# A change to a kernel

A Trainium2 kernel in Tile for eight cores. Each change is traced through the code before it is run; then its result is given, and at the end why.

## The inputs

From the reference program:

~~~python
D_MODEL = 1024
BATCH = 1
SEQ = 256
DEPTH = 2
HEAD_DIM = 64
N_MIXERS = 4
N_HEADS = D_MODEL // (N_MIXERS * HEAD_DIM)
W_A = N_HEADS * HEAD_DIM
W_B = N_HEADS * HEAD_DIM
W_C = N_HEADS * HEAD_DIM
W_D = N_HEADS * HEAD_DIM
D_MIX = W_A + W_B + W_C + W_D
IN_COLS = 3 * W_A + 2 * W_B + 3 * W_C + 3 * W_D
MOBA_BLOCK = 256
MOBA_TOPK = 3
MOBA_Q_CHUNK = 32
SGU_CHUNK = 128
CONV_WIDTH = 3
DILATED_PATTERNS = ((128, 1), (512, 4), (2048, 16))
D_FF = 2816
N_EXPERTS = 8
TOP_K = 2
MOE_BLOCK = 256
N_DENSE = (DEPTH + 1) // 2
N_MOE = DEPTH // 2
RMS_EPS = 1e-6
LN_EPS = 1e-5
ATTN_SCALE = HEAD_DIM ** -0.5
kernel_name = 'hybrid_moba_sgu_conv_dilated_moe_block'
_drawn_inputs = setup_float32
def setup_float32(seed: int = 0) -> dict:
    key = jax.random.key(0)
    ks = jax.random.split(key, 18)
    def nrm(k, shape, scale):
        return jax.random.normal(k, shape, jnp.float32) * scale
    return {
        'x': nrm(ks[0], (BATCH, SEQ, D_MODEL), 1.0),
        'g_mix': 1.0 + nrm(ks[1], (DEPTH, D_MODEL), 0.02),
        'w_in': nrm(ks[2], (DEPTH, D_MODEL, IN_COLS), D_MODEL ** -0.5),
        'sgu_ln_g': 1.0 + nrm(ks[3], (DEPTH, W_B), 0.02),
        'sgu_w': nrm(ks[4], (DEPTH, N_HEADS, SGU_CHUNK, SGU_CHUNK), SGU_CHUNK ** -0.5),
        'sgu_b': nrm(ks[5], (DEPTH, N_HEADS, SGU_CHUNK), 0.02),
        'conv_w': nrm(ks[6], (DEPTH, CONV_WIDTH, W_C), CONV_WIDTH ** -0.5),
        'w_out': nrm(ks[7], (DEPTH, D_MIX, D_MODEL), D_MIX ** -0.5),
        'g_ffn': 1.0 + nrm(ks[8], (DEPTH, D_MODEL), 0.02),
        'dense_w_gate': nrm(ks[9], (N_DENSE, D_MODEL, D_FF), D_MODEL ** -0.5),
        'dense_w_up': nrm(ks[10], (N_DENSE, D_MODEL, D_FF), D_MODEL ** -0.5),
        'dense_w_down': nrm(ks[11], (N_DENSE, D_FF, D_MODEL), D_FF ** -0.5),
        'router_w': nrm(ks[12], (N_MOE, D_MODEL, N_EXPERTS), D_MODEL ** -0.5),
        'moe_w_gate': nrm(ks[13], (N_MOE, N_EXPERTS, D_MODEL, D_FF), D_MODEL ** -0.5),
        'moe_w_up': nrm(ks[14], (N_MOE, N_EXPERTS, D_MODEL, D_FF), D_MODEL ** -0.5),
        'moe_w_down': nrm(ks[15], (N_MOE, N_EXPERTS, D_FF, D_MODEL), D_FF ** -0.5),
        'g_final': 1.0 + nrm(ks[16], (D_MODEL,), 0.02),
    }
def setup_float32(seed=0):
    import zlib
    import numpy as np
    out = dict(_drawn_inputs(seed))
    spreads = {}
    factors = {'sgu_ln_g': 3.694, 'sgu_b': 3.52, 'g_final': 2.862}
    for name, (base, spread) in spreads.items():
        noise = np.random.default_rng([zlib.crc32(name.encode()), seed]).standard_normal(out[name].shape)
        drawn = base * np.exp(spread * noise) if base else spread * noise
        out[name] = __import__('jax').numpy.asarray(drawn.astype(out[name].dtype))
    for name, factor in factors.items():
        out[name] = (out[name] * factor).astype(out[name].dtype)
    return out
def setup_inputs():
    return {k: jnp.asarray(v).astype(jnp.bfloat16) for k, v in setup_float32(0).items()}
~~~

## The kernel

This version passes the check below. Parts that the changes do not touch are left out, as marked.

~~~python
import numpy as np
import concourse.bass as bass
from concourse import mybir
BF = mybir.dt.bfloat16
F32 = mybir.dt.float32
I32 = mybir.dt.int32
ACTF = mybir.ActivationFunctionType
ALU = mybir.AluOpType
AX = mybir.AxisListType
ALL = ("core_a", "core_b", "hbm")
CAP = 88
NL = [1.6, 1.9, 6.5, 0.5, 0.5, 3.3, 5.5, 5.0, 3.3]
NEG = -1.0e30
GC1 = 0.044715 ** 0.5
def input_shard_spec():
    return {
        "conv_w": (None, None, ALL),
        "sgu_ln_g": (None, ALL),
        "w_out": (None, None, ALL),
        "dense_w_gate": (None, None, ALL),
        "dense_w_up": (None, None, ALL),
        "dense_w_down": (None, None, ALL),
        "moe_w_gate": (None, ALL, None, None),
        "moe_w_up": (None, ALL, None, None),
        "moe_w_down": (None, ALL, None, None),
    }
def _tables():
# ... lines 28 to 33 left out
    for c in range(8):
        cnt = causal.astype(int) if c < 4 else cnt_d
        b = np.where(cnt > 0, np.log(np.maximum(cnt, 1)), NEG).astype(np.float32)
        per_core[c, :, 0:128] = b[0:128, 0:128]
# ... lines 38 to 41 left out
    def __init__(self, tc, eng):
        self._tc, self._eng = tc, eng
    def __getattr__(self, name):
        f = getattr(self._eng, name)
        if not callable(f):
            return f
        def call(*a, **k):
            r = f(*a, **k)
            if hasattr(r, "ins"):
                self._tc.keep_in_program_order(r)
            return r
        return call
def kernel(tc, ins, outs):
    nc = tc.nc
    V, S, G, T, Y = (InOrder(tc, e) for e in (nc.vector, nc.scalar, nc.gpsimd, nc.tensor, nc.sync))
    GROUP = [list(range(8))]
    t_core = nc.inline_tensor(_tables(), name="tab_core")
    SYNC = mybir.DependencyInfo(mybir.DependencyClass.Sync, mybir.DependencyReason.DATA)
    def after(dma, inst):
        if inst is not None:
            tc.add_manual_dep(dma.ins, inst.ins.name, SYNC, reason="pace")
    with tc.sbuf_pool(name="sb", bufs=1) as sb, tc.psum_pool(name="ps", bufs=1) as ps, \
            tc.sbuf_pool(name="wk", bufs=1) as wk:
        x_tok = sb.tile([128, 2, 1024], BF, name="x_tok", tag="B")
        gr = sb.tile([16, 128], BF, name="gr")
        gr2 = sb.tile([16, 128], BF, name="gr2")
        wi = [sb.tile([128, 8, 352], BF, name=f"wi{l}", tag=f"m{5 + l}") for l in range(2)]
        core = sb.tile([128, 392], F32, name="core")
        bias = core[:, 0:384]
        emask = core[:, 384:392]
        wsg2 = sb.tile([128, 2, 128], BF, name="wsg2")
        bsr = sb.tile([1, 2, 128], BF, name="bsr")
        cw2 = sb.tile([32, 2, 3], BF, name="cw2")
        lngb = sb.tile([128, 2, 32], BF, name="lngb")
        wo_t = sb.tile([128, 2, 8, 128], BF, name="wo", tag="wo")
        wo = [wo_t[:, 0], wo_t[:, 1]]
        xs_tok = sb.tile([128, 2, 128], BF, name="xs_tok", tag="gb")
        rtr = sb.tile([128, 8], BF, name="rtr")
        wgu = sb.tile([128, 2, 8, 352], BF, name="wgu", tag="m1")
        wg, wu = wgu[:, 0], wgu[:, 1]
        wd = sb.tile([128, 8, 3, 128], BF, name="wd", tag="m2")
        mg = sb.tile([128, 8, 2816], BF, name="mg")
        mu = sb.tile([128, 8, 2816], BF, name="mu")
        onesb = sb.tile([128, 512], BF, name="onesb")
        onesf_t = sb.tile([128, 128], F32, name="onesf")
        onesf = onesf_t[:]
        ident = sb.tile([128, 128], BF, name="ident")
        identf_t = sb.tile([128, 128], F32, name="identf")
        identf = identf_t[:]
        tri = sb.tile([128, 128], BF, name="tri")
        triu_t = sb.tile([128, 128], F32, name="triu")
        triu = triu_t[:]
        negh = sb.tile([128, 2], F32, name="negh")
        iot = sb.tile([128, 256], F32, name="iot")
        gallf = sb.tile([128, 4, 8], F32, name="gallf")
        halfr = sb.tile([1, 32], BF, name="halfr")
        resid = sb.tile([128, 256], F32, name="resid0", tag="r0")
        gslf = sb.tile([128, 4], F32, name="gslf")
        rtrf = sb.tile([128, 8], F32, name="rtrf")
        dcw = sb.tile([32, 6, 32], BF, name="dcw")
        lngf = sb.tile([128, 2, 32], F32, name="lngf")
        wT = [sb.tile([128, 128], BF, name=f"wT{l}") for l in range(2)]
        scr = sb.tile([128, 4], F32, name="scr")
        def warm(n):
            pd = ps.tile([128, 512], F32, name="pd", tag="pd")
            for _ in range(n):
                T.matmul(pd[:], onesb[:, 0:128], onesb[:], start=True, stop=True)
        xr = ins["x"][0].rearrange("(t p) d -> p t d", p=128)
        Y.dma_start(out=x_tok[:, 0, :], in_=xr[:, 0, :])
        Y.dma_start(out=gr[0:16, :], in_=ins["g_mix"][:].rearrange("l (t p) -> (l t) p", p=128))
        Y.dma_start(out=x_tok[:, 1, :], in_=xr[:, 1, :])
        pid = Y.partition_id()
        def wi_parts(l, E, p, names, put=None):
            put = put or (lambda us, o, i: E.dma_start(out=o, in_=i))
            w = ins["w_in"][l].rearrange("(t p) d -> p t d", p=128)
            hb = p * 64 + (p // 4) * 1792
            if "v" in names:
                for t in range(0, 8, 4):
                    put(0.22, wi[l][:, t:t + 4, 192:224], w[:, t:t + 4, bass.ds(p * 32 + 1024, 32)])
            if "a" in names:
                for n in (2, 0, 1):
                    put(0.73, wi[l][:, :, n * 64:(n + 1) * 64], w[:, :, bass.ds(hb + n * 256, 64)])
            if "u" in names:
                put(0.45, wi[l][:, :, 224:256], w[:, :, bass.ds(p * 32 + 768, 32)])
                for n in range(3):
                    put(0.45, wi[l][:, :, 256 + 32 * n:288 + 32 * n],
                        w[:, :, bass.ds(p * 32 + 1280 + 256 * n, 32)])
        def load_wo(l, put=lambda us, o, i: Y.dma_start(out=o, in_=i)):
            w = ins["w_out"][l]
            put(0.36, wo[l][0:64, 0:4, :], w[0:256].rearrange("(r p) c -> p r c", p=64))
            put(0.36, wo[l][0:64, 4:8, :], w[768:1024].rearrange("(r p) c -> p r c", p=64))
            put(0.36, wo[l][64:96, :, :], w[256:512].rearrange("(r p) c -> p r c", p=32))
            put(0.36, wo[l][96:128, :, :], w[512:768].rearrange("(r p) c -> p r c", p=32))
        wi_parts(0, Y, pid, "au")
        Y.dma_start(out=core[:], in_=t_core[bass.ds(pid, 1)].rearrange("o p f -> p (o f)"))
        Y.dma_start(out=xs_tok[:], in_=xr[:, :, bass.ds(pid * 128, 128)])
        load_wo(0)
        for w_, nm in ((wg, "dense_w_gate"), (wu, "dense_w_up")):
            for k in range(0, 8, 2):
                Y.dma_start(out=w_[:, k:k + 2, :], in_=ins[nm][0].rearrange("(t p) d -> p t d", p=128)[:, k:k + 2, :])
        dwn = ins["dense_w_down"][0].rearrange("(R q) c -> R q c", R=8)
        mgs = ins["moe_w_gate"][0, 0].rearrange("(t p) f -> p t f", p=128)
        mus = ins["moe_w_up"][0, 0].rearrange("(t p) f -> p t f", p=128)
        mds = ins["moe_w_down"][0, 0].rearrange("(i p) c -> p i c", p=128)
        queue = []
        def later(us, out, in_):
            queue.append((us, out, in_))
        for R in range(0, 8, 4):
            later(0.8, wd[:, R:R + 4, 0:2, :].rearrange("p R j c -> p R (j c)"),
                  dwn[R:R + 4, 0:256, :].rearrange("R (p j) c -> p R (j c)", j=2))
        for R in range(0, 8, 4):
            later(0.55, wd[0:96, R:R + 4, 2, :], dwn[R:R + 4, 256:352, :].rearrange("R p c -> p R c"))
        wi_parts(1, None, pid, "vau", later)
        load_wo(1, later)
        for a in range(0, 2816, 704):
            for k in range(8):
                for (o, i) in ((mg, mgs), (mu, mus)):
                    later(0.55, o[:, k, a:a + 704], i[:, k, a:a + 704])
        def pump(us, inst=None):
            first = True
            while queue and us > 0:
                t, o, i = queue.pop(0)
                us -= t
                d = Y.dma_start(out=o, in_=i)
                if first:
                    after(d, inst)
                first = False
        pump(NL[0])
        V.memset(onesb[:], 1.0)
        G.affine_select(out=ident[:], in_=onesb[:, 0:128], pattern=[[-1, 128]], compare_op=ALU.is_equal, fill=0.0, base=0, channel_multiplier=1)
        V.memset(onesf, 1.0)
        gpid = G.partition_id()
        wi_parts(0, G, gpid, "v")
        G.affine_select(out=identf_t[:], in_=onesf, pattern=[[-1, 128]], compare_op=ALU.is_equal, fill=0.0, base=0, channel_multiplier=1)
# ... lines 176 to 178 left out
        G.dma_start(out=lngb[:], in_=ins["sgu_ln_g"][:].unsqueeze(0).broadcast_to([128, 2, 32]))
# ... lines 180 to 183 left out
        ss0 = wk.tile([128, 2], F32, name="ss0")
        junk = sb.tile([128, 1024], BF, name="junk", tag="A")
        junk2 = sb.tile([128, 1024], BF, name="junk2", tag="m0")
        pgr = ps.tile([128, 32], BF, name="pgr", tag="p2")
        xT0 = sb.tile([128, 8, 256], BF, name="xT0", tag="m3")
        px = [ps.tile([128, 4, 256], BF, name=f"px{q}", tag=f"p{q}") for q in range(2)]
        def xtrans(t):
            for k in range(8):
                T.transpose(px[k // 4][:, k % 4, t * 128:(t + 1) * 128], x_tok[:, t, k * 128:(k + 1) * 128], ident[:])
        S.activation(junk[:], x_tok[:, 0, :], ACTF.Square, scale=1.0 / 32.0, accum_out=ss0[:, 0:1])
        xtrans(0)
        T.transpose(pgr[:, 0:16], gr[0:16, :], ident[0:16, 0:16])
        xtrans(1)
        warm(3)
        V.tensor_copy(gallf[:, 0:2].rearrange("p a b -> p (a b)"), pgr[:, 0:16])
        V.tensor_tensor_reduce(junk2[:], x_tok[:, 1, :], x_tok[:, 1, :], 1.0 / 1024.0, 0.0, ALU.mult, ALU.add, ss0[:, 1:2])
        rstd0 = wk.tile([128, 2], F32, name="rstd")
        V.tensor_scalar(rstd0[:], ss0[:], 1e-6, None, ALU.add)
        G.tensor_tensor(rstd0[:], rstd0[:], negh[:], ALU.pow)
        for k in range(8):
            if k % 4 < 2:
                S.activation(xT0[:, k, :], px[k // 4][:, k % 4, :], ACTF.Copy, scale=gallf[:, 0, k:k + 1])
            else:
                V.tensor_scalar(xT0[:, k, :], px[k // 4][:, k % 4, :], gallf[:, 0, k:k + 1], None, ALU.mult)
        G.dma_start(out=wsg2[:], in_=ins["sgu_w"][:, bass.ds(gpid // 2, 1)].rearrange("l o p f -> p (l o) f"))
        G.dma_start(out=gr2[:], in_=ins["g_ffn"][:].rearrange("l (t p) -> (l t) p", p=128))
        G.dma_start(out=bsr[:], in_=ins["sgu_b"][:, bass.ds(gpid // 2, 1), :].rearrange("l o f -> o l f"))
        G.affine_select(out=triu_t[:], in_=onesf, pattern=[[1, 128]], compare_op=ALU.is_ge, fill=0.0, base=0, channel_multiplier=-1)
        gb = [None]
        def late_loads():
            gb[0] = sb.tile([128, 2, 128], BF, name="gb", tag="gb")
            G.dma_start(out=gb[0][:, 0, :], in_=ins["g_ffn"][1:2, bass.ds(gpid * 128, 128)].broadcast_to([128, 128]))
            G.dma_start(out=gb[0][:, 1, :], in_=ins["g_final"][bass.ds(gpid * 128, 128)].unsqueeze(0).broadcast_to([128, 128]))
            G.dma_start(out=rtr[:], in_=ins["router_w"][0, bass.ds(gpid * 128, 128), :])
            G.affine_select(out=tri[:], in_=onesb[:, 0:128], pattern=[[1, 128]], compare_op=ALU.is_gt, fill=0.0, base=0, channel_multiplier=-1)
            G.iota(iot[:], [[1, 256]], base=0, channel_multiplier=0, allow_small_or_imprecise_dtypes=True)
        def consts_mixer():
            V.tensor_tensor(dcw[:], ident[0:32, 0:32].unsqueeze(1).broadcast_to([32, 6, 32]),
                            cw2[:].rearrange("p l k -> p (l k)").unsqueeze(2).broadcast_to([32, 6, 32]), ALU.mult)
            V.tensor_scalar(lngf[:], lngb[:], 0.25, None, ALU.mult)
        def consts_w():
            pt = ps.tile([128, 2, 128], BF, name="ptr", tag="prb")
            for l in range(2):
                T.transpose(pt[:, l, :], wsg2[:, l, :], ident[:])
            return pt
        def consts_resid():
            pg2 = ps.tile([128, 16], BF, name="pg2", tag="p5")
            T.transpose(pg2[:], gr2[:], ident[0:16, 0:16])
            V.tensor_copy(gallf[:, 2:4].rearrange("p a b -> p (a b)"), pg2[:])
            gm = wk.tile([128, 4, 8], F32, name="gm")
            G.tensor_tensor(gm[:], gallf[:], emask.unsqueeze(1).broadcast_to([128, 4, 8]), ALU.mult)
            V.tensor_reduce(gslf[:], gm[:], axis=AX.X, op=ALU.add)
            pt = ps.tile([128, 256], BF, name="ptr2", tag="p3")
            for t in range(2):
                T.transpose(pt[:, t * 128:(t + 1) * 128], xs_tok[:, t, :], ident[:])
            S.copy(resid[:], pt[:])
        rst = [sb.tile([128, 8, 4], F32, name=f"rst{l}") for l in range(2)]
        ry = [sb.tile([128, 8, 256], BF, name="ry0", tag="A"), sb.tile([128, 8, 256], BF, name="ry1")]
        rx = [sb.tile([128, 8, 256], BF, name="rx0", tag="B"), sb.tile([128, 8, 256], BF, name="rx1")]
        rss = [sb.tile([128, 8, 2], F32, name=f"rss{n}") for n in range(2)]
        ract = sb.tile([128, 3, 8, 256], BF, name="ract", tag="m0")
        rxt = sb.tile([128, 8, 2, 128], BF, name="rxt")
        rlg = sb.tile([128, 8, 18], F32, name="rlg")
        rfs = sb.tile([128, 8, 2], F32, name="rfs")
        rdm = sb.tile([128, 8, 4], F32, name="rdm")
        rfin = sb.tile([128, 8, 2, 128], BF, name="rfin")
        bufs = [rdm, rfin, *rst, *ry, *rx, *rss, ract, rxt, rlg, rfs]
        NS = 2 + 2 + 2 + 2 + 3 + 2 + 3 + 2 + 1
        with tc.collective(replica_groups=GROUP, shared_outs=[b[:] for b in bufs], sems=NS) as cc:
            sems = list(cc.sems)
            def gather(dst, src):
                s = sems.pop(0)
                inc = cc.remote_dma_broadcast_einops(dst, src, remote_sem=s, repeat="R p f -> S p R f")
                cc.wait_inc(s, inc, acquire=[dst])
            def bcast(r):
                dg = wk.tile([128, 2, 128], F32, name="dg")
                pb = ps.tile([128, 256], F32, name="prb", tag="prb")
                for t in range(2):
                    V.tensor_scalar(dg[:, t, :], identf, r[:, t:t + 1], None, ALU.mult)
                    T.matmul(pb[:, t * 128:(t + 1) * 128], onesf, dg[:, t, :], start=True, stop=True)
                return pb
            def send_x(n, psum, resid_in, gcol, resid_out, rg, nload):
                xg = wk.tile([128, 256], BF, name="xg")
                i = V.scalar_tensor_tensor(xg[:], psum[:], gslf[:, gcol:gcol + 1], rg[:], ALU.mult, ALU.add)
                gather(rx[n][:], xg[:])
                V.tensor_tensor(resid_out[:], psum[:], resid_in[:], ALU.add)
                sq = wk.tile([128, 256], BF, name="sq")
                S.activation(sq[:], resid_out[:], ACTF.Square)
                pss = ps.tile([128, 2], F32, name="pss", tag="p0")
                for t in range(2):
                    T.matmul(pss[:, t:t + 1], sq[:, t * 128:(t + 1) * 128], onesb[:, 0:1], start=True, stop=True)
                ss = wk.tile([128, 2], F32, name="ss")
                i = V.tensor_scalar(ss[:], pss[:], 1.0 / 1024.0, 0.125e-6, ALU.mult, ALU.add)
                gather(rss[n][:], ss[:])
                pump(nload, i)
            def scaled_resid(r, gcol):
                rg = wk.tile([128, 256], F32, name="rg", tag="rg")
                V.tensor_scalar(rg[:], r[:], gslf[:, gcol:gcol + 1], None, ALU.mult)
                return rg
            def recv_rstd(n):
                s = wk.tile([128, 2], F32, name="ssr")
                V.tensor_reduce(s[:], rss[n][:].rearrange("p R t -> p t R"), axis=AX.X, op=ALU.add)
                r = wk.tile([128, 2], F32, name="rstd")
                G.tensor_tensor(r[:], s[:], negh[:], ALU.pow)
                return r
            def z_matmuls(l, xT):
                W = wi[l]
                ptk = ps.tile([128, 2, 96], F32, name="ptk", tag="p2")
                for t in range(2):
                    for k in range(8):
                        T.matmul(ptk[:, t, :], xT[:, k, t * 128:(t + 1) * 128], W[:, k, 128:224], start=k == 0, stop=k == 7)
                pqk = ps.tile([128, 256], F32, name="pqk", tag="p3")
                for k in range(8):
                    T.matmul(pqk[:], W[:, k, 0:128], xT[:, k, :], start=k == 0, stop=k == 7)
                return ptk, pqk
            def z2_matmuls(l, xT):
                pz2 = ps.tile([128, 256], F32, name="pz2", tag="p4")
                for k in range(8):
                    T.matmul(pz2[:], wi[l][:, k, 224:352], xT[:, k, :], start=k == 0, stop=k == 7)
                return pz2
            def mixer(l, xT, ptk, pqk, rstd, nload, nmid):
                rb = bcast(rstd)
                pz2 = z2_matmuls(l, xT)
                zv = wk.tile([128, 2, 32], F32, name="zv")
                qv = wk.tile([128, 2, 32], F32, name="qv")
                vB = wk.tile([128, 2, 32], F32, name="vB")
                st = wk.tile([128, 4], F32, name="st")
                jk = wk.tile([128, 32], F32, name="jk")
                kT = wk.tile([64, 256], BF, name="kT")
                qT = wk.tile([64, 256], BF, name="qT")
# ... lines 314 to 327 left out
                psc = ps.tile([128, 384], F32, name="psc", tag="p5")
# ... lines 329 to 336 left out
                z2 = wk.tile([128, 256], F32, name="z2")
                V.tensor_tensor(z2[:], pz2[:], rbs[:], ALU.mult)
                uq = wk.tile([128, 256], F32, name="uq")
                S.activation(uq[0:32, :], z2[0:32, :], ACTF.Square, scale=GC1)
                sc = wk.tile([128, 384], F32, name="sc", tag="u4")
                nm = wk.tile([128, 2], F32, name="nm")
                pr = wk.tile([128, 384], BF, name="pr")
                zz = wk.tile([128, 2], F32, name="zz")
                dz = wk.tile([128, 2, 128], BF, name="dz")
                rz = wk.tile([128, 2], F32, name="rz")
                vA = wk.tile([128, 2, 64], BF, name="vA")
# ... lines 348 to 354 left out
                zc = wk.tile([32, 258], BF, name="zc")
# ... lines 356 to 361 left out
                sm = wk.tile([128, 4], F32, name="sm")
                V.tensor_reduce(sm[:], rst[l][:].rearrange("p R t -> p t R"), axis=AX.X, op=ALU.add)
                va = wk.tile([128, 2], F32, name="va")
                V.scalar_tensor_tensor(va[:], sm[:, 0:2], -1.0 / 262144.0, sm[:, 0:2], ALU.mult, ALU.mult)
                V.scalar_tensor_tensor(va[:], sm[:, 2:4], 1.0 / 1024.0, va[:], ALU.mult, ALU.add)
                rs = wk.tile([128, 2], F32, name="rs")
                G.tensor_tensor(rs[:], va[:], negh[:], ALU.pow)
                mean = wk.tile([128, 2], F32, name="mean")
# ... lines 370 to 373 left out
                pyy = ps.tile([128, 256], F32, name="pyy", tag="p1")
# ... lines 375 to 377 left out
                ppt = ps.tile([128, 384], F32, name="ppt", tag="p0")
# ... lines 379 to 381 left out
                pT = wk.tile([128, 384], BF, name="pT")
                S.copy(pT[:], ppt[:])
                yT = wk.tile([128, 256], BF, name="yT")
# ... lines 385 to 387 left out
                vn = wk.tile([128, 2, 32], BF, name="vn")
                for t in range(2):
                    V.scalar_tensor_tensor(vn[:, t, :], vB[:, t, :], mean[:, t:t + 1], lngf[:, l, :], ALU.subtract, ALU.mult)
                ws = wk.tile([128, 2, 128], BF, name="ws")
# ... lines 392 to 396 left out
                gu = wk.tile([128, 256], F32, name="gu")
                V.scalar_tensor_tensor(gu[64:96, :], uq[0:32, :], 1.0, z2[0:32, :], ALU.add, ALU.mult)
                psv = ps.tile([128, 256], F32, name="psv", tag="p2")
# ... lines 400 to 405 left out
                gather(ry[l][:], yT[:])
                pump(nload, i)
            rbs = sb.tile([128, 256], F32, name="rbs")
            z0 = z_matmuls(0, xT0)
            mixer(0, xT0, *z0, rstd0, NL[1], 0)
            consts_resid()
            late_loads()
            rg0 = scaled_resid(resid, 2)
            S.activation(scr[:, 1:2], scr[:, 1:2], ACTF.Silu)
            warm(7)
            px1 = ps.tile([128, 256], F32, name="px1", tag="p2")
            for R in range(8):
                T.matmul(px1[:], wo[0][:, R, :], ry[0][:, R, :], start=R == 0, stop=R == 7)
            resid1 = sb.tile([128, 256], F32, name="resid1", tag="r1")
            send_x(0, px1, resid, 2, resid1, rg0, NL[2])
            warm(8)
            def ffn_mm(j, p):
                m = 128 if j < 2 else 96
                pgu = ps.tile([128, 2, 256], F32, name="pgu", tag=p)
                for n, w in enumerate((wg, wu)):
                    for k in range(8):
                        lw = w[:, k, j:256:2] if j < 2 else w[:, k, 256:352]
                        T.matmul(pgu[0:m, n, :], lw, rx[0][:, k, :], start=k == 0, stop=k == 7)
                return pgu
            rstd1 = recv_rstd(0)
            pgus = [ffn_mm(0, "p3")]
            rb1 = bcast(rstd1)
            for j in range(1, 3):
                pgus.append(ffn_mm(j, f"p{3 + j}"))
            S.copy(rbs[:], rb1[:])
            last = None
            for j in range(3):
                m = 128 if j < 2 else 96
                pgu = pgus[j]
                gs = wk.tile([128, 2, 256], F32, name="gs", tag="u1")
                V.tensor_tensor(gs[0:m, 0, :], pgu[0:m, 0, :], rbs[0:m], ALU.mult)
                sl = wk.tile([128, 256], F32, name="sl", tag="u3", bufs=2)
                S.activation(sl[0:m], gs[0:m, 0, :], ACTF.Silu)
                V.tensor_tensor(gs[0:m, 1, :], pgu[0:m, 1, :], rbs[0:m], ALU.mult)
                at = wk.tile([128, 256], BF, name="at", bufs=2)
                last = V.tensor_tensor(at[0:m], sl[0:m], gs[0:m, 1, :], ALU.mult)
                gather(ract[0:m, j, :, :], at[0:m, :])
                pump(NL[3 + j], last)
            rg1 = scaled_resid(resid1, 1)
            S.activation(scr[:, 2:3], scr[:, 2:3], ACTF.Exp)
            gbf = sb.tile([128, 2, 128], F32, name="gbf")
            G.tensor_copy(gbf[:], gb[0][:])
            G.tensor_copy(rtrf[:], rtr[:])
            G.tensor_scalar(rtrf[:], rtrf[:], gslf[:, 3:4], None, ALU.mult)
            warm(4)
            px2 = ps.tile([128, 256], F32, name="px2", tag="p2")
            n = 0
            for j in range(3):
                m = 128 if j < 2 else 96
                for R in range(8):
                    T.matmul(px2[:], wd[0:m, R, j, :], ract[0:m, j, R, :], start=n == 0, stop=n == 23)
                    n += 1
                if j < 2:
                    warm(4)
            resid2 = sb.tile([128, 256], F32, name="resid2", tag="r0")
            send_x(1, px2, resid1, 1, resid2, rg1, NL[6])
            res2t = sb.tile([128, 2, 128], F32, name="res2t", tag="r2")
            prt = ps.tile([128, 256], F32, name="prt", tag="p1")
            for t in range(2):
                T.transpose(prt[:, t * 128:(t + 1) * 128], resid2[:, t * 128:(t + 1) * 128], identf)
            S.copy(res2t[:].rearrange("p t c -> p (t c)"), prt[:])
            warm(8)
            rstd2 = recv_rstd(1)
            z1 = z_matmuls(1, rx[1])
            mixer(1, rx[1], *z1, rstd2, NL[8], NL[7])
            warm(7)
            px3T = ps.tile([128, 256], F32, name="px3T", tag="p3")
            for R in range(8):
                T.matmul(px3T[:], wo[1][:, R, :], ry[1][:, R, :], start=R == 0, stop=R == 7)
            px3 = ps.tile([128, 2, 128], F32, name="px3", tag="p2")
            def px3_mm(t):
                for R in range(8):
                    T.matmul(px3[:, t, :], ry[1][:, R, t * 128:(t + 1) * 128], wo[1][:, R, :], start=R == 0, stop=R == 7)
            px3_mm(0)
            x3T = wk.tile([128, 256], F32, name="x3T", tag="rg")
            V.tensor_tensor(x3T[:], px3T[:], resid2[:], ALU.add)
            sq3 = wk.tile([128, 256], BF, name="sq")
            S.activation(sq3[:], x3T[:], ACTF.Square)
            plg = ps.tile([128, 18], F32, name="plg", tag="p0")
            for t in range(2):
                T.matmul(plg[:, t * 8:(t + 1) * 8], x3T[:, t * 128:(t + 1) * 128], rtrf[:], start=True, stop=True)
            for t in range(2):
                T.matmul(plg[:, 16 + t:17 + t], sq3[:, t * 128:(t + 1) * 128], onesb[:, 0:1], start=True, stop=True)
            px3_mm(1)
            lgs = wk.tile([128, 18], F32, name="lgs")
            V.tensor_copy(lgs[:, 0:16], plg[:, 0:16])
            i = V.tensor_scalar(lgs[:, 16:18], plg[:, 16:18], 1.0 / 1024.0, 0.125e-6, ALU.mult, ALU.add)
            gather(rlg[:], lgs[:])
            pump(1e9, i)
            x3 = sb.tile([128, 2, 128], F32, name="x3", tag="r1")
            V.tensor_tensor(x3[:], px3[:], res2t[:], ALU.add)
            xg3 = sb.tile([128, 2, 128], BF, name="xg3")
            i = V.tensor_tensor(xg3[:], x3[:], gbf[:, 0, :].unsqueeze(1).broadcast_to([128, 2, 128]), ALU.mult)
            gather(rxt[:].rearrange("p R t c -> p R (t c)"), xg3[:].rearrange("p t c -> p (t c)"))
            MD = [(0, 2, "m5"), (2, 4, "m3"), (4, 7, "m2"), (7, 12, "m1"), (12, 18, "m0"), (18, 20, "m6"), (20, 22, "A")]
            md = {}
            for (a, b, tg) in MD:
                t_ = sb.tile([128, b - a, 1024], BF, name=f"md{a}", tag=tg)
                for f in range(a, b):
                    md[f] = t_[:, f - a, :]
                if a < 20:
                    for f in range(a, b):
                        Y.dma_start(out=md[f], in_=mds[:, f, :])
                else:
                    for h in range(0, 1024, 512):
                        Y.dma_start(out=t_[:, :, h:h + 512], in_=mds[:, a:b, h:h + 512])
            warm(7)
            lsum = wk.tile([128, 18], F32, name="lsum")
            V.tensor_reduce(lsum[:], rlg[:].rearrange("p R t -> p t R"), axis=AX.X, op=ALU.add)
            rstd3 = wk.tile([128, 2], F32, name="rstd3")
            G.tensor_tensor(rstd3[:], lsum[:, 16:18], negh[:], ALU.pow)
            m8 = wk.tile([128, 2, 8], F32, name="m8")
            sel8 = wk.tile([128, 2, 8], BF, name="sel8")
            dd = wk.tile([128, 2, 9], F32, name="dd")
            so = wk.tile([128, 2], F32, name="so")
            jk8 = wk.tile([128, 8], F32, name="jk8")
# ... lines 527 to 530 left out
            prk = ps.tile([128, 3, 8], F32, name="prk", tag="p5")
# ... lines 532 to 537 left out
            ro = wk.tile([128, 2], F32, name="ro")
# ... lines 539 to 543 left out
            def take(s0, m):
                P = wk.tile([128, 2, m], BF, name="P" if m == CAP else "Po")
                for t in range(2):
                    V.tensor_scalar(P[:, t, :], iot[:, s0:s0 + m], ro[:, t:t + 1], so[:, t:t + 1], ALU.is_equal, ALU.mult)
                hg = wk.tile([128, 8, m], BF, name="hg" if m == CAP else "hgo", tag="u4" if m == CAP else "hgo")
                nb = 4 if m == CAP else 2
                for q in range(8 // nb):
                    ph = ps.tile([128, nb, m], F32, name="ph", tag=f"p{q % 2}")
# ... lines 552 to 560 left out
            rank = sb.tile([128, 2, 8], F32, name="rank")
            V.tensor_copy(rank[:], prk[:, 0:2, :])
            cnt_f = wk.tile([128, 1], F32, name="cnt_f")
            V.tensor_reduce(cnt_f[:], prk[:, 2, :], axis=AX.X, op=ALU.max)
            cnt_i = wk.tile([128, 1], I32, name="cnt_i")
# ... lines 566 to 571 left out
            den = wk.tile([128, 2], F32, name="den")
            V.tensor_scalar(den[:], dd[:, :, 8], 1.0, None, ALU.add)
            V.reciprocal(den[:], den[:])
            gate = sb.tile([128, 2, 8], F32, name="gate")
            for t in range(2):
                V.scalar_tensor_tensor(gate[:, t, :], dd[:, t, 0:8], den[:, t:t + 1], sel8[:, t, :], ALU.mult, ALU.mult)
            SC = sb.tile([CAP, 8, 256], BF, name="SC", tag="B")
            def scatter_cols(s0, m, R):
                pgr_ = wk.tile([128, 2, 128], BF, name="PG", bufs=4)
                for t in range(2):
                    V.tensor_scalar(pgr_[:, t, 0:m], iot[:, s0:s0 + m], rank[:, t, R:R + 1], gate[:, t, R:R + 1],
                                    ALU.is_equal, ALU.mult)
                return pgr_
            def scatter_trans(q, pgs, m):
                pt = ps.tile([m, 4, 256], BF, name="pgt", tag="prb")
                for r in range(4):
                    for t in range(2):
                        T.transpose(pt[:, r, t * 128:(t + 1) * 128], pgs[r][:, t, 0:m], ident[:])
                return pt
            FG = [(0, 4), (4, 8), (8, 12), (12, 16), (16, 20), (20, 22)]
            def exchange(dst, src):
                s = sems.pop(0)
                inc = cc.remote_dma_broadcast_einops(dst, src, remote_sem=s, rearrange="R p S f -> S p R f")
                cc.wait_inc(s, inc, acquire=[dst])
            def combine(pm, parts):
                for t in range(2):
                    n = 0
                    for (sc_, d) in parts:
                        for R in range(8):
                            i = T.matmul(pm[:, t, :], sc_[:, R, t * 128:(t + 1) * 128], d[:, R, :], start=n == 0,
                                     stop=n == 8 * len(parts) - 1)
                            n += 1
                return i
            act = wk.tile([128, 22, CAP], BF, name="act", tag="u1")
            pgs = []
            for fi, (a, b) in enumerate(FG):
                nt = b - a
                pg = ps.tile([128, 4, CAP], F32, name="pg", tag=f"p{2 + 2 * (fi % 2)}")
                pu = ps.tile([128, 4, CAP], F32, name="pu", tag=f"p{3 + 2 * (fi % 2)}")
# ... lines 611 to 615 left out
                sg = wk.tile([128, 4, CAP], F32, name="sg", tag="u3", bufs=2)
# ... lines 617 to 627 left out
            py = [ps.tile([128, 4, CAP], F32, name=f"py{h}", tag=f"p{h}") for h in range(2)]
            def down(f, h):
                for c in range(4):
                    T.matmul(py[h][:, c, :], md[f][:, (4 * h + c) * 128:(4 * h + c + 1) * 128], act[:, f, :],
                             start=f == 0 and c == 0, stop=f == 21 and c == 3)
# ... lines 633 to 637 left out
            ysl = wk.tile([128, 8, CAP], BF, name="ysl", tag="u4")
            pyt = [ps.tile([CAP, 4, 128], BF, name=f"pyt{h}", tag=f"p{2 + h}") for h in range(2)]
            yv = wk.tile([CAP, 8, 128], BF, name="yv")
# ... lines 641 to 653 left out
            pm0 = ps.tile([128, 2, 128], F32, name="pm", tag="pd")
            last = combine(pm0, [(SC, dst0)])
            SL = 256 - CAP
            slots = [(CAP, 128), (CAP + 128, SL - 128)]
            lds, (cnt,) = nc.values_load_multi_w_load_instructions(cnt_i[0:1, 0:1], min_val=0, max_val=256)
            for ld in lds:
                if ld.ins.engine == last.ins.engine:
                    tc.add_manual_dep(ld.ins, last.ins.name,
                                      mybir.DependencyInfo(mybir.DependencyClass.NoSync, mybir.DependencyReason.DATA),
                                      reason="order")
            with tc.If(cnt > CAP):
                hgo = take(CAP, SL)
                pyo = [[ps.tile([m, 512], F32, name=f"pyo{n}{h}", tag=("p0", "p1", "p4", "p5")[2 * n + h]) for h in range(2)]
                       for n, (_, m) in enumerate(slots)]
                for f in range(22):
                    pg = ps.tile([128, SL], F32, name="pgo", tag="p2")
                    pu = ps.tile([128, SL], F32, name="puo", tag="p3")
# ... lines 671 to 673 left out
                    sgo = wk.tile([128, SL], F32, name="sgo", tag="rg")
                    S.activation(sgo[:], pg[:], ACTF.Silu)
                    ao = wk.tile([128, SL], BF, name="ao")
# ... lines 677 to 681 left out
                pmo = ps.tile([128, 2, 128], F32, name="pmo", tag="p2")
                parts = []
                for n, (a, m) in enumerate(slots):
                    yo = wk.tile([128, 8, 128], BF, name="yo", tag="yv")
# ... lines 686 to 689 left out
                    sco = (wk if n else sb).tile([128, 8, 256], BF, name="sco", tag="u1" if n else "wo")
# ... lines 691 to 697 left out
            x4 = sb.tile([128, 2, 128], F32, name="x4", tag="r2")
            V.tensor_tensor(x4[:], pm0[:], x3[:], ALU.add)
            x4g = sb.tile([128, 2, 128], BF, name="x4g")
            fs = wk.tile([128, 2], F32, name="fs")
            jk3 = wk.tile([128, 128], F32, name="jk3")
            jk4 = wk.tile([128, 128], F32, name="jk4")
# ... lines 704 to 708 left out
            fsum = wk.tile([128, 2], F32, name="fsum")
            V.tensor_reduce(fsum[:], rfs[:].rearrange("p R t -> p t R"), axis=AX.X, op=ALU.add)
            V.tensor_scalar(fsum[:], fsum[:], 1e-6, None, ALU.add)
            rf = wk.tile([128, 2], F32, name="rf")
            G.tensor_tensor(rf[:], fsum[:], negh[:], ALU.pow)
            ot = sb.tile([128, 2, 8, 128], BF, name="ot", tag="B")
# ... lines 715 to 721 left out
~~~

## The check

Each version is built for the chip and then run in the instruction-level simulator with its race detector on. The run must end, and the outputs must be finite and agree with the reference within bounds. A version can fail by a data race, a semaphore race, a deadlock, NaN or inf, wrong values, a read of memory that it has not written, or a refusal by the build. The simulator fills memory that was never written with NaN and refuses most reads of bytes that still belong to an earlier tile. Tile gives a tile its slot at its first write; tiles of one tag take their slots in the order in which the code first writes them, while other ready work may be reordered; a deadlock over slots is found when the kernel is built. The race detector takes semaphore waits and drains, with what follows from them, as order. Queue order serves between TensorE's matmuls and transposes, except in the row-tile case below; on another engine it does not order a compute instruction's write after an earlier compute instruction's read, whatever the distance. It also counts as data races, when nothing orders them, two engines on one PSUM bank and 32-partition quadrant, reads included; two matmuls from different row tiles of one tiling mode into one bank and quadrant; and two Pool instructions in which different Q7 cores both read or both write the same 16 partitions, the cores being counted from each operand's start partition. A wait on an engine's compute instruction covers its earlier compute instructions. Most reads of SBUF or PSUM bytes last written under another tensor's name are refused, padding included.

## Change 1, to the kernel above

~~~diff
--- before.py
+++ after.py
@@ -9,7 +9,7 @@
 AX = mybir.AxisListType
 ALL = ("core_a", "core_b", "hbm")
 CAP = 88
-NL = [1.6, 1.9, 6.5, 0.5, 0.5, 3.3, 5.5, 5.0, 3.3]
+NL = [1.6, 1.9, 4.5, 1.6, 1.6, 2.2, 5.5, 5.0, 3.3]
 NEG = -1.0e30
 GC1 = 0.044715 ** 0.5
 def input_shard_spec():
@@ -19,7 +19,7 @@
         "w_out": (None, None, ALL),
         "dense_w_gate": (None, None, ALL),
         "dense_w_up": (None, None, ALL),
-        "dense_w_down": (None, None, ALL),
+        "dense_w_down": (None, ALL, None),
         "moe_w_gate": (None, ALL, None, None),
         "moe_w_up": (None, ALL, None, None),
         "moe_w_down": (None, ALL, None, None),
@@ -75,11 +75,11 @@
         lngb = sb.tile([128, 2, 32], BF, name="lngb")
         wo_t = sb.tile([128, 2, 8, 128], BF, name="wo", tag="wo")
         wo = [wo_t[:, 0], wo_t[:, 1]]
-        xs_tok = sb.tile([128, 2, 128], BF, name="xs_tok", tag="gb")
+        grow = sb.tile([1, 2, 128], BF, name="grow")
         rtr = sb.tile([128, 8], BF, name="rtr")
         wgu = sb.tile([128, 2, 8, 352], BF, name="wgu", tag="m1")
         wg, wu = wgu[:, 0], wgu[:, 1]
-        wd = sb.tile([128, 8, 3, 128], BF, name="wd", tag="m2")
+        wd = sb.tile([128, 3, 1024], BF, name="wd", tag="m2")
         mg = sb.tile([128, 8, 2816], BF, name="mg")
         mu = sb.tile([128, 8, 2816], BF, name="mu")
         onesb = sb.tile([128, 512], BF, name="onesb")
@@ -111,6 +111,7 @@
         Y.dma_start(out=gr[0:16, :], in_=ins["g_mix"][:].rearrange("l (t p) -> (l t) p", p=128))
         Y.dma_start(out=x_tok[:, 1, :], in_=xr[:, 1, :])
         pid = Y.partition_id()
+        tpid = T.partition_id()
         def wi_parts(l, E, p, names, put=None):
             put = put or (lambda us, o, i: E.dma_start(out=o, in_=i))
             w = ins["w_in"][l].rearrange("(t p) d -> p t d", p=128)
@@ -134,23 +135,19 @@
             put(0.36, wo[l][96:128, :, :], w[512:768].rearrange("(r p) c -> p r c", p=32))
         wi_parts(0, Y, pid, "au")
         Y.dma_start(out=core[:], in_=t_core[bass.ds(pid, 1)].rearrange("o p f -> p (o f)"))
-        Y.dma_start(out=xs_tok[:], in_=xr[:, :, bass.ds(pid * 128, 128)])
         load_wo(0)
         for w_, nm in ((wg, "dense_w_gate"), (wu, "dense_w_up")):
             for k in range(0, 8, 2):
                 Y.dma_start(out=w_[:, k:k + 2, :], in_=ins[nm][0].rearrange("(t p) d -> p t d", p=128)[:, k:k + 2, :])
-        dwn = ins["dense_w_down"][0].rearrange("(R q) c -> R q c", R=8)
         mgs = ins["moe_w_gate"][0, 0].rearrange("(t p) f -> p t f", p=128)
         mus = ins["moe_w_up"][0, 0].rearrange("(t p) f -> p t f", p=128)
         mds = ins["moe_w_down"][0, 0].rearrange("(i p) c -> p i c", p=128)
         queue = []
         def later(us, out, in_):
             queue.append((us, out, in_))
-        for R in range(0, 8, 4):
-            later(0.8, wd[:, R:R + 4, 0:2, :].rearrange("p R j c -> p R (j c)"),
-                  dwn[R:R + 4, 0:256, :].rearrange("R (p j) c -> p R (j c)", j=2))
-        for R in range(0, 8, 4):
-            later(0.55, wd[0:96, R:R + 4, 2, :], dwn[R:R + 4, 256:352, :].rearrange("R p c -> p R c"))
+        for j in range(3):
+            m = 128 if j < 2 else 96
+            later(0.8, wd[0:m, j, :], ins["dense_w_down"][0][j * 128:j * 128 + m, :])
         wi_parts(1, None, pid, "vau", later)
         load_wo(1, later)
         for a in range(0, 2816, 704):
@@ -209,11 +206,9 @@
         G.dma_start(out=gr2[:], in_=ins["g_ffn"][:].rearrange("l (t p) -> (l t) p", p=128))
         G.dma_start(out=bsr[:], in_=ins["sgu_b"][:, bass.ds(gpid // 2, 1), :].rearrange("l o f -> o l f"))
         G.affine_select(out=triu_t[:], in_=onesf, pattern=[[1, 128]], compare_op=ALU.is_ge, fill=0.0, base=0, channel_multiplier=-1)
-        gb = [None]
         def late_loads():
-            gb[0] = sb.tile([128, 2, 128], BF, name="gb", tag="gb")
-            G.dma_start(out=gb[0][:, 0, :], in_=ins["g_ffn"][1:2, bass.ds(gpid * 128, 128)].broadcast_to([128, 128]))
-            G.dma_start(out=gb[0][:, 1, :], in_=ins["g_final"][bass.ds(gpid * 128, 128)].unsqueeze(0).broadcast_to([128, 128]))
+            G.dma_start(out=grow[:, 0, :], in_=ins["g_ffn"][1:2, bass.ds(gpid * 128, 128)])
+            G.dma_start(out=grow[:, 1, :], in_=ins["g_final"][bass.ds(gpid * 128, 128)].unsqueeze(0))
             G.dma_start(out=rtr[:], in_=ins["router_w"][0, bass.ds(gpid * 128, 128), :])
             G.affine_select(out=tri[:], in_=onesb[:, 0:128], pattern=[[1, 128]], compare_op=ALU.is_gt, fill=0.0, base=0, channel_multiplier=-1)
             G.iota(iot[:], [[1, 256]], base=0, channel_multiplier=0, allow_small_or_imprecise_dtypes=True)
@@ -235,20 +230,20 @@
             V.tensor_reduce(gslf[:], gm[:], axis=AX.X, op=ALU.add)
             pt = ps.tile([128, 256], BF, name="ptr2", tag="p3")
             for t in range(2):
-                T.transpose(pt[:, t * 128:(t + 1) * 128], xs_tok[:, t, :], ident[:])
+                T.transpose(pt[:, t * 128:(t + 1) * 128], x_tok[:, t, bass.ds(tpid * 128, 128)], ident[:])
             S.copy(resid[:], pt[:])
         rst = [sb.tile([128, 8, 4], F32, name=f"rst{l}") for l in range(2)]
         ry = [sb.tile([128, 8, 256], BF, name="ry0", tag="A"), sb.tile([128, 8, 256], BF, name="ry1")]
         rx = [sb.tile([128, 8, 256], BF, name="rx0", tag="B"), sb.tile([128, 8, 256], BF, name="rx1")]
         rss = [sb.tile([128, 8, 2], F32, name=f"rss{n}") for n in range(2)]
-        ract = sb.tile([128, 3, 8, 256], BF, name="ract", tag="m0")
+        rpart = sb.tile([128, 8, 256], BF, name="rpart", tag="m0")
         rxt = sb.tile([128, 8, 2, 128], BF, name="rxt")
         rlg = sb.tile([128, 8, 18], F32, name="rlg")
         rfs = sb.tile([128, 8, 2], F32, name="rfs")
         rdm = sb.tile([128, 8, 4], F32, name="rdm")
         rfin = sb.tile([128, 8, 2, 128], BF, name="rfin")
-        bufs = [rdm, rfin, *rst, *ry, *rx, *rss, ract, rxt, rlg, rfs]
-        NS = 2 + 2 + 2 + 2 + 3 + 2 + 3 + 2 + 1
+        bufs = [rdm, rfin, *rst, *ry, *rx, *rss, rpart, rxt, rlg, rfs]
+        NS = 2 + 2 + 2 + 2 + 1 + 2 + 3 + 2 + 1
         with tc.collective(replica_groups=GROUP, shared_outs=[b[:] for b in bufs], sems=NS) as cc:
             sems = list(cc.sems)
             def gather(dst, src):
@@ -269,6 +264,7 @@
                 V.tensor_tensor(resid_out[:], psum[:], resid_in[:], ALU.add)
                 sq = wk.tile([128, 256], BF, name="sq")
                 S.activation(sq[:], resid_out[:], ACTF.Square)
+                warm(3)
                 pss = ps.tile([128, 2], F32, name="pss", tag="p0")
                 for t in range(2):
                     T.matmul(pss[:, t:t + 1], sq[:, t * 128:(t + 1) * 128], onesb[:, 0:1], start=True, stop=True)
@@ -418,50 +414,66 @@
                 T.matmul(px1[:], wo[0][:, R, :], ry[0][:, R, :], start=R == 0, stop=R == 7)
             resid1 = sb.tile([128, 256], F32, name="resid1", tag="r1")
             send_x(0, px1, resid, 2, resid1, rg0, NL[2])
-            warm(8)
+            warm(2)
             def ffn_mm(j, p):
                 m = 128 if j < 2 else 96
                 pgu = ps.tile([128, 2, 256], F32, name="pgu", tag=p)
                 for n, w in enumerate((wg, wu)):
                     for k in range(8):
-                        lw = w[:, k, j:256:2] if j < 2 else w[:, k, 256:352]
-                        T.matmul(pgu[0:m, n, :], lw, rx[0][:, k, :], start=k == 0, stop=k == 7)
+                        T.matmul(pgu[0:m, n, :], w[:, k, j * 128:j * 128 + m], rx[0][:, k, :], start=k == 0, stop=k == 7)
                 return pgu
-            rstd1 = recv_rstd(0)
-            pgus = [ffn_mm(0, "p3")]
-            rb1 = bcast(rstd1)
-            for j in range(1, 3):
-                pgus.append(ffn_mm(j, f"p{3 + j}"))
-            S.copy(rbs[:], rb1[:])
-            last = None
-            for j in range(3):
+            def ffn_act(j, pgu):
                 m = 128 if j < 2 else 96
-                pgu = pgus[j]
                 gs = wk.tile([128, 2, 256], F32, name="gs", tag="u1")
                 V.tensor_tensor(gs[0:m, 0, :], pgu[0:m, 0, :], rbs[0:m], ALU.mult)
                 sl = wk.tile([128, 256], F32, name="sl", tag="u3", bufs=2)
                 S.activation(sl[0:m], gs[0:m, 0, :], ACTF.Silu)
                 V.tensor_tensor(gs[0:m, 1, :], pgu[0:m, 1, :], rbs[0:m], ALU.mult)
                 at = wk.tile([128, 256], BF, name="at", bufs=2)
-                last = V.tensor_tensor(at[0:m], sl[0:m], gs[0:m, 1, :], ALU.mult)
-                gather(ract[0:m, j, :, :], at[0:m, :])
-                pump(NL[3 + j], last)
+                i = V.tensor_tensor(at[0:m], sl[0:m], gs[0:m, 1, :], ALU.mult)
+                return at, i
+            def ffn_down(j, at):
+                m = 128 if j < 2 else 96
+                for c in range(8):
+                    T.matmul(pac[c // 2][:, c % 2, :], wd[0:m, j, c * 128:(c + 1) * 128], at[0:m, :],
+                             start=j == 0 and c % 2 == 0, stop=j == 2 and c % 2 == 1)
+            rstd1 = recv_rstd(0)
+            pg0 = ffn_mm(0, "p3")
+            rb1 = bcast(rstd1)
+            pg1 = ffn_mm(1, "p4")
+            S.copy(rbs[:], rb1[:])
+            pac = [ps.tile([128, 2, 256], F32, name=f"pac{n}", tag=("p0", "p1", "p2", "pd")[n]) for n in range(4)]
+            a0, i = ffn_act(0, pg0)
+            pump(NL[3], i)
+            ffn_down(0, a0)
+            pg2 = ffn_mm(2, "p5")
+            a1, i = ffn_act(1, pg1)
+            ffn_down(1, a1)
+            a2, i = ffn_act(2, pg2)
+            pump(NL[4], i)
+            ffn_down(2, a2)
+            fpart = sb.tile([128, 8, 256], BF, name="fpart", tag="A")
+            S.activation(scr[:, 2:3], scr[:, 2:3], ACTF.Exp)
+            for n in range(4):
+                if n % 2:
+                    i = V.tensor_copy(fpart[:, 2 * n:2 * n + 2, :], pac[n][:])
+                else:
+                    S.copy(fpart[:, 2 * n:2 * n + 2, :], pac[n][:])
+            s_ = sems.pop(0)
+            inc = cc.remote_dma_broadcast_einops(rpart[:], fpart[:], remote_sem=s_, rearrange="R p S f -> S p R f")
+            cc.wait_inc(s_, inc, acquire=[rpart[:]])
+            pump(NL[5], i)
             rg1 = scaled_resid(resid1, 1)
-            S.activation(scr[:, 2:3], scr[:, 2:3], ACTF.Exp)
             gbf = sb.tile([128, 2, 128], F32, name="gbf")
-            G.tensor_copy(gbf[:], gb[0][:])
+            pgb = ps.tile([128, 256], F32, name="pgb", tag="p3")
+            T.matmul(pgb[:], onesb[0:1, 0:128], grow[:].rearrange("o a b -> o (a b)"), start=True, stop=True)
+            S.copy(gbf[:].rearrange("p a b -> p (a b)"), pgb[:])
             G.tensor_copy(rtrf[:], rtr[:])
             G.tensor_scalar(rtrf[:], rtrf[:], gslf[:, 3:4], None, ALU.mult)
-            warm(4)
+            warm(6)
             px2 = ps.tile([128, 256], F32, name="px2", tag="p2")
-            n = 0
-            for j in range(3):
-                m = 128 if j < 2 else 96
-                for R in range(8):
-                    T.matmul(px2[:], wd[0:m, R, j, :], ract[0:m, j, R, :], start=n == 0, stop=n == 23)
-                    n += 1
-                if j < 2:
-                    warm(4)
+            for R in range(8):
+                T.matmul(px2[:], ident[:], rpart[:, R, :], start=R == 0, stop=R == 7)
             resid2 = sb.tile([128, 256], F32, name="resid2", tag="r0")
             send_x(1, px2, resid1, 1, resid2, rg1, NL[6])
             res2t = sb.tile([128, 2, 128], F32, name="res2t", tag="r2")
@@ -469,7 +481,7 @@
             for t in range(2):
                 T.transpose(prt[:, t * 128:(t + 1) * 128], resid2[:, t * 128:(t + 1) * 128], identf)
             S.copy(res2t[:].rearrange("p t c -> p (t c)"), prt[:])
-            warm(8)
+            warm(3)
             rstd2 = recv_rstd(1)
             z1 = z_matmuls(1, rx[1])
             mixer(1, rx[1], *z1, rstd2, NL[8], NL[7])
~~~

### Trace

1. The hunks in order.
- `NL` changes the pump budgets.
- `dense_w_down` is sharded on rows.
- `xs_tok` (tag gb) goes and `grow` [1,2,128] comes.
- `wd` becomes [128,3,1024], tag m2.
- `tpid` is added on the tensor queue.
- The `wd` loads become three DMAs.
- `gb` loads become `grow` loads.
- `consts_resid` transposes a slice of `x_tok` (tag B).
- `ract` becomes `rpart` (tag m0), and `NS` loses 2.
- `send_x` gains `warm(3)`.
- The FFN holds partial sums in `pac` (p0, p1, p2, pd), sends `fpart` (tag A), and adds eight parts into `px2`.
- `gbf` comes from a matmul into p3; warm counts change.

2. Pacing. Does `NL` lose a load? `pump(1e9, i)` still empties the queue, and `pump` only orders DMAs. `NL[3]`, `NL[4]` and `NL[5]` are each used once. Closed.

3. Shapes of the down weights. 2816/8 = 352 rows per core. j=0 takes rows 0:128, j=1 takes 128:256, j=2 takes 256:352 with m=96. `wd` is 3*1024*2 = 6144 B, as was 8*3*128*2. Gate columns were `j:256:2`, matching the old `(p j)` row order; now `j * 128:j * 128 + m` matches rows j*128+p. Rows 96..127 at j=2 are neither loaded nor read, since both operands use `0:m`. Closed by those slices.

4. PSUM in `ffn_down`. Each `pac[n]` is 2*256*4 = 2048 B, one bank. At j=0, c=0 has start and clears the bank's bits; c=1 has no start, finds its columns clear and overwrites. At j=1 all add. At j=2 only 96 rows contract, but the output still has M=128, so every quadrant is covered. c=7 writes `pac[3][:, 1, :]`. Disjoint columns with one `first_mm` per bank is the form the Trainium skill's PSUM page allows. Closed.

5. Do banks collide or cycle? `pss` (p0) is read by `V.tensor_scalar` in `send_x`; `px1` (p2) by V there too; `pyy` (p1) belongs to the mixer. The warm tile in pd has no later reader, and no `warm` is called between `pac` and its copies. `pg0`, `pg1`, `pg2` use p3, p4, p5 and `rb1` uses prb. `pg2` matmuls sit between down groups but in another bank. `warm(6)` comes after the pac copies and can wait for them. `pgb` takes p3 after `ffn_act(0, pg0)`. No wait runs backwards here.

6. SBUF rings in the FFN. `at` has two buffers; `a2` needs `a0` read by `ffn_down(0, a0)`, which precedes `ffn_mm(2)` in the tensor order. `gs` (u1) has one buffer: its last reader for j=0 is the V multiply, before the next V write. Closed.

7. Exchange. `fpart[:, S, :]` holds output chunk S: n=0 gives 0,1 and n=3 gives 6,7. `rearrange="R p S f -> S p R f"` sends chunk S to core S at slot R, the form `exchange` uses. Identity matmuls sum R=0..7 in fp32. bf16 rounding of the parts is small. `fpart` takes tag A after `ry0`, whose last reads are the `px1` matmuls, and `md20` takes A later. Semaphores: three gathers become one exchange, so 3 -> 1 in `NS` agrees.

8. `grow` and `gbf`. Both halves are loaded in `late_loads` before the matmul. K=1 with `onesb[0:1, 0:128]` spreads the row over 128 partitions; both operands start at partition 0. `S.copy` fills all 256 columns. `pgb` is 1 KiB. Closed.

9. `xs_tok` is gone. Does `x_tok[:, t, bass.ds(tpid * 128, 128)]` give the same data? `xs_tok` held columns pid*128..+128 of both token halves; `x_tok` holds 1024 columns, and the last core reads 896:1024. The offset register is on the tensor queue, the engine that issues the transpose. Values are right if the bytes still belong to `x_tok`.

10. Do they? `x_tok` is `tag="B"` in a pool of `bufs=1`. `rx[0]` is `name="rx0", tag="B"`, also 4096 B, so the two occupy the same bytes. Formerly the last readers of `x_tok` were `xtrans(0)`, `xtrans(1)`, the Square and `tensor_tensor_reduce`, all written before `with tc.collective(... shared_outs=[b[:] for b in bufs], sems=NS)`. Now two transposes read it in `consts_resid()`, called after `mixer(0, ...)`, inside the collective.

11. When does `rx0` need its slot? `shared_outs` names `rx0` at the collective's entry, since peers must know where they may write and this core must have given up the bytes before it signals ready. If the claim were only at `gather(rx[n][:], xg[:])`, it would follow `consts_resid()` and pass. The printed calls carry no per-gather ready from the receiver: `gather` pops one semaphore, sends and waits. A peer can send its `xg` once it has all of `ry[0]`, and this core sends its `yT` before `consts_resid()`. So without a claim at entry nothing in the calls would protect `x_tok` from a peer. The entry is thus the place where `rx0` is taken.

12. Follow that claim. Slot B is freed by `x_tok`'s release, which depends on all its accessors, now including the two late transposes. `T` is an `InOrder` queue: those transposes stand behind the mixer's matmuls. The mixer uses `rst[0]`: `V.tensor_reduce(sm[:], rst[l][:]...)`, feeding `mean`, `vn` and the SGU matmuls into `psv`. `rst[0]` arrives only through the collective. Chain: entry waits for slot B; slot B waits for the transposes; they wait for mixer matmuls; these wait for `rst[0]`; that waits for the entry. This is a cycle, found over slots when the kernel is built. The mixer's `rst` send is in an omitted line, but its reduction is printed.

13. Do other shared tiles repeat the fault? `ry0` (A) follows `junk`, and `rpart` (m0) follows `junk2`; both are finished before the entry. `rx1`, `ry1`, `rxt` and `rfin` have their own slots. Only tag B has a former tenant read after the entry.

14. Weighing. The FFN rewrite, banks, semaphores and `grow` close. The moved read of `x_tok` is the fault: a slot cycle between `x_tok` and `rx0`. A race with a peer's write would be the second form if the entry took no slot, and a pass the third if readiness were signalled per gather. The forecast is a deadlock over tag B, reported at build.

Verdict before the run: it deadlocks (chance of passing: 22 in 100).

### Result

The version deadlocked.

~~~text
concourse.bass_interp.DeadlockException: Deadlock detected!
Tile rx0_237 (needed by I-248, InstRemoteDMABroadcastHostgenTriggerAnt from kernel.py::247) is waiting for a slot of tag 'B' of pool 'sb' (bufs=1); all of that tag's slots are held by x_tok_103.
If the tiles on a line above must be live at the same time, raise bufs= for their tag or give some of them another tag.
Core 0, ins I-309, InstRemoteDMABroadcastHostgenTriggerAnt from kernel.py::251 deadlocked waiting for instruction I-248, InstRemoteDMABroadcastHostgenTriggerAnt from kernel.py::247 to complete in instruction I-309
Core 0, ins I-310, InstRemoteWaitInc from kernel.py::252 deadlocked waiting for instruction I-309, InstRemoteDMABroadcastHostgenTriggerAnt from kernel.py::251 to complete in instruction I-310
Core 0, ins I-310, InstRemoteWaitInc from kernel.py::252 deadlocked waiting for instruction I-248, InstRemoteDMABroadcastHostgenTriggerAnt from kernel.py::247 to start in instruction I-310
Core 0, ins I-346, InstMemset from kernel.py::49 deadlocked waiting for instruction I-310, InstRemoteWaitInc from kernel.py::252 to start in instruction I-346
Core 0, ins I-353, InstTensorReduce from kernel.py::49 deadlocked waiting for instruction I-310, InstRemoteWaitInc from kernel.py::252 to complete in instruction I-353
Core 0, ins I-355, InstTensorScalarPtr from kernel.py::49 deadlocked waiting for instruction I-353, InstTensorReduce from kernel.py::49 to complete in instruction I-355
Core 0, ins I-356, InstTensorScalarPtr from kernel.py::49 deadlocked waiting for instruction I-355, InstTensorScalarPtr from kernel.py::49 to complete in instruction I-356
~~~

## Trying a fix

Step 12 found this cycle. I-248 at line 247 is the collective's entry, which needs `rx0` in tag B, held by `x_tok`; the first `gather`, I-309, waits for I-248, and the wait I-310 waits for both. Moving the `x_tok` transposes ahead of the entry frees the slot.

~~~diff
--- before.py
+++ after.py
@@ -207,4 +207,8 @@
         G.dma_start(out=bsr[:], in_=ins["sgu_b"][:, bass.ds(gpid // 2, 1), :].rearrange("l o f -> o l f"))
         G.affine_select(out=triu_t[:], in_=onesf, pattern=[[1, 128]], compare_op=ALU.is_ge, fill=0.0, base=0, channel_multiplier=-1)
+        pxs = ps.tile([128, 256], BF, name="ptr2", tag="p3")
+        for t in range(2):
+            T.transpose(pxs[:, t * 128:(t + 1) * 128], x_tok[:, t, bass.ds(tpid * 128, 128)], ident[:])
+        S.copy(resid[:], pxs[:])
         def late_loads():
             G.dma_start(out=grow[:, 0, :], in_=ins["g_ffn"][1:2, bass.ds(gpid * 128, 128)])
@@ -229,8 +233,4 @@
             G.tensor_tensor(gm[:], gallf[:], emask.unsqueeze(1).broadcast_to([128, 4, 8]), ALU.mult)
             V.tensor_reduce(gslf[:], gm[:], axis=AX.X, op=ALU.add)
-            pt = ps.tile([128, 256], BF, name="ptr2", tag="p3")
-            for t in range(2):
-                T.transpose(pt[:, t * 128:(t + 1) * 128], x_tok[:, t, bass.ds(tpid * 128, 128)], ident[:])
-            S.copy(resid[:], pt[:])
         rst = [sb.tile([128, 8, 4], F32, name=f"rst{l}") for l in range(2)]
         ry = [sb.tile([128, 8, 256], BF, name="ry0", tag="A"), sb.tile([128, 8, 256], BF, name="ry1")]
~~~

Every reader of `x_tok` now precedes the collective and needs only the token loads, `ident` and the core number, so slot B can be released. Bank p3 goes to `ptr2` before `pqk`, and `resid` keeps r0 until `resid2`; no space is added. The remaining risk is what the deadlock hid: the register offset on the tensor queue, the `pac` banks and the reuse of tag A by `fpart`. Each recounts cleanly, so a pass is likelier. Chance of passing: 80 in 100.

The patched version passed the check.

The run confirms that the cycle over tag `B` is gone and that nothing it hid fails the check; the patched version was not run on a chip. That I-309 is "the first `gather`" rests on a left-out line of the mixer. The patch cures the fault and keeps the direct slice of `x_tok`. It gives up the late place of the residual's transposes: `pqk` now takes bank p3 after their copy. No other printed place needs mending.

## Why change 1 failed

In this build a tile named in `shared_outs` needs its slot at the collective's entry, so every read of that slot's earlier tile must be able to finish without data from the collective. The code alone does not state when the claim falls; the run's message does. Before the change `xs_tok`, with tag `gb`, served the late transposes, and the printed reads of `x_tok` all came before the entry.

On a chip. The build stops while the instructions are being ordered, so no program exists and nothing reaches a chip.

The trace in hindsight. Steps 10 to 12 decided it. One detail of step 11 is false: `gather` does not itself wait, since `cc.wait_inc` holds no engine here and this core's later accesses to the buffers in `acquire=` wait for the count. The forecast does not turn on it, because the reduce over `rst[0]` is such an access. The recounts hold: 2 × 1024 × 2 = 4096 B for `x_tok`, 8 × 256 × 2 = 4096 B for `rx0`, and 352 = 128 + 128 + 96 rows. Step 11 inferred when `shared_outs` takes its slots, and the message settles it. Step 12 rested on the left-out `rst` send; the message agrees with it but does not name its operands. The peer-write race of step 14 was conditional on no slot being taken at entry, which the message rules out. The patched version has no printed `x_tok` read after the entry and keeps the register offset on the tensor queue, so that offset was not the fault.

To carry over. When a change moves a read or a write of a tile past the entry of a collective, check whether its tag also serves a tile in `shared_outs`. In this case the slot is claimed at the entry, so every access to the earlier tile must be able to finish without waiting for anything that itself waits for that entry.
